# A change to a kernel

A Trainium2 kernel in raw Bass. Each change is traced through the code before it is run; then its result is given, and at the end why.

## The inputs

From the reference program:

~~~python
D_MODEL = 1024
BATCH = 1
SEQ = 256
DEPTH = 2
HEAD_DIM = 64
HGRN_WIDTH = D_MODEL // 4
HGRN_HEADS = HGRN_WIDTH // HEAD_DIM
HGRN_KEY_DIM = HEAD_DIM
HGRN_VAL_DIM = HEAD_DIM
HGRN_KEY_WIDTH = HGRN_HEADS * HGRN_KEY_DIM
HGRN_CHUNK = 64
ATTN_WIDTH = 3 * D_MODEL // 8
ATTN_HEADS = ATTN_WIDTH // HEAD_DIM
DILATED_PAIRS = ((128, 1), (512, 4), (2048, 16))
ATTN_BLOCK = 128
NUM_BUCKETS = 32
MAX_DISTANCE = 2048
SSM_WIDTH = D_MODEL - HGRN_WIDTH - ATTN_WIDTH
SSM_HEADS = SSM_WIDTH // HEAD_DIM
SSM_GROUPS = 2
SSM_STATE = 128
SSM_CONV = 4
SSM_CHUNK = 64
SSM_CONV_CH = SSM_WIDTH + 2 * SSM_GROUPS * SSM_STATE
MIX_WIDTH = HGRN_WIDTH + ATTN_WIDTH + SSM_WIDTH
IN_SIZES = (HGRN_KEY_WIDTH, HGRN_KEY_WIDTH, HGRN_WIDTH, HGRN_WIDTH, ATTN_WIDTH, ATTN_WIDTH, ATTN_WIDTH, SSM_WIDTH, SSM_CONV_CH, SSM_HEADS)
IN_COLS = 2 * HGRN_KEY_WIDTH + 2 * HGRN_WIDTH + 3 * ATTN_WIDTH + SSM_WIDTH + SSM_CONV_CH + SSM_HEADS
PEER_HEADS = 8
PEER_NKEYS = 128
PEER_DKEY = 128
def setup_inputs(seed=0):
    out = dict(first_inputs(seed))
    for name, value in second_inputs(seed + 1).items():
        if name != "x":
            out[name + "_2"] = value
    return out
def setup_inputs(seed=0):
    import zlib
    import numpy as np
    out = dict(_drawn_inputs(seed))
    spreads = {}
    factors = {'hgrn_norm_w': 5.056,
     'q_norm_w': 8.0,
     'k_norm_w': 8.0,
     'rel_bias': 2.783,
     'ssm_d': 4.402,
     'ffn_norm_w': 8.0,
     'ret_gn_2': 8.0,
     'sg_ln_2': 8.0,
     'norm_xa_2': 8.0,
     'norm_mem_2': 8.0,
     'norm_ffn_2': 3.745,
     'final_norm_2': 2.852}
    for name, (base, spread) in spreads.items():
        noise = np.random.default_rng([zlib.crc32(name.encode()), seed]).standard_normal(out[name].shape)
        drawn = base * np.exp(spread * noise) if base else spread * noise
        out[name] = jnp.asarray(drawn.astype(out[name].dtype))
    for name, factor in factors.items():
        out[name] = (out[name] * factor).astype(out[name].dtype)
    return out
~~~

## The kernel

This version passes the check below. Parts that the changes do not touch are left out, as marked.

~~~python
from collections import defaultdict
from contextlib import ExitStack, contextmanager
import numpy as np
import concourse.bass as bass
from concourse import mybir
ALU = mybir.AluOpType
ACT = mybir.ActivationFunctionType
AX = mybir.AxisListType
F32 = mybir.dt.float32
F32R = mybir.dt.float32r
U32 = mybir.dt.uint32
F16 = mybir.dt.float16
I32 = mybir.dt.int32
P = 128
T = 256
D = 1024
TT = T // P
KD = D // P
DEPTH = 2
EPS = 1e-6
NEG = -1e30
BIG = 3e38
HEAD = 64
HG_HEADS, AT_HEADS, SS_HEADS = 4, 6, 6
HG_W, AT_W, SS_W = HG_HEADS * HEAD, AT_HEADS * HEAD, SS_HEADS * HEAD
GROUPS = 2
CONV_CH = SS_W + 2 * GROUPS * 128
CONV_TILES = CONV_CH // P
IN1 = 4 * HG_W + 3 * AT_W + SS_W + CONV_CH + SS_HEADS
BUCKETS, MAX_DISTANCE = 32, 2048
REL = T + P - 1
NKEYS, TOPK, PEER_HEADS = 128, 16, 8
HC = PEER_HEADS * 2
CHUNK = 64
SPANS = [32, 16, 8, 4, 2, 1]
MASKED = [16, 8, 4, 2, 1]
TINY = 1e-36
BLOCKS = NKEYS // 2
GROUP = 8
GROUPS_OF_TOKENS = T // GROUP
GATE_BANKS = (0, 2)
GATE_SCALE = 2.0 ** 14
FEW = GROUP // 2
SUMS = T // FEW
# ... lines 45 to 50 stand in the diff
LEAD = HELD // 2 - 2
GATE_SPLIT = [LEAD, LEAD + 1]
QUARTER = [6 + 2 * n for n in range(GROUPS_OF_TOKENS)]
LEAD_SPLIT = [1, 2, 3, 5, 6, 8, 9, 10, 12, 13]
LEAD_LOADS = [2, 0, 1, 3, 5, 4, 6, 7, 8, 9, 10, 12, 11, 13, *GATE_SPLIT]
LEAD_PLACE = {0: (1, 0), 1: (0, 1), 2: (0, 0), 3: (1, 1)}
for _n, _b in enumerate(LEAD_LOADS[4:]):
    LEAD_PLACE[_b] = LEAD_PLACE[_n]
LEAD_PLACE.update((b, ((0, 0), (1, 0), (0, 1))[b % 3]) for b in range(len(LEAD_LOADS), HELD))
LEAD_PLACE.update((b, (b % 2, 0)) for b in range(HELD, HELD + 2))
LOADS = LEAD_LOADS + list(range(len(LEAD_LOADS), HELD + 2))
LEAD_SLOTS = 5
FIRST_TURN = GATE_SPLIT[-1] + 1
OWN_X = FIRST_TURN + 2
TURNS = 2 * (HELD - FIRST_TURN)
TURN_HIGH = [next(s for s in range(GROUPS_OF_TOKENS) if QUARTER[s] >= 4 * (FIRST_TURN - LEAD) - 5 + 2 * n) for n in range(TURNS)]
TURN_LOW = [1] + [min(s + 2, GROUPS_OF_TOKENS) for s in TURN_HIGH[1:]]
LOWS = {"sort_keys0": ((1, 0), (1, 1), (2, 0), (2, 1), (3, 0), (3, 1), (5, 0)), "sort_pairs0": ((5, 1), (6, 0), (6, 1)),
        "sort_keys1": ((8, 0), (8, 1), (9, 0), (9, 1), (10, 0), (10, 1), (12, 0)), "sort_pairs1": ((12, 1), (13, 0), (13, 1))}
OUT_SLOTS = 3
HELD_SLOTS = 4
BACK = {15 + 2 * k: k for k in range(8)}
IN2 = 3 * 256 + 2 * 256 + 2 * 512 + 512 + 3 * D
RET_HEADS, RET_V = 4, 128
D_FF = 2816
KF = D_FF // P
HYBRID_BLOCKS = [
    ("w_in", 0, KD, 0, 512), ("w_in", 0, KD, 512, 256), ("w_in", 0, KD, 768, 512), ("w_in", 0, KD, 1280, 512),
    ("w_in", 0, KD, 2560, 512), ("w_in", 0, KD, 3072, 390), ("w_in", 0, KD, 1792, 512), ("w_in", 0, KD, 2304, 256),
    ("w_out", 0, KD, 0, 512), ("w_out", 0, KD, 512, 512),
    ("peer_w_query", 0, KD, 0, 512), ("peer_w_query", 0, KD, 512, 512),
]
MIX_ORDER = [(8, 0), (8, 1), (9, 0), (9, 1), (8, 2), (8, 3), (9, 2), (9, 3)]
FRONT = [(j, n) for j, block in enumerate(HYBRID_BLOCKS[:8]) for n in range(2 if block[4] == 256 else 4)] + MIX_ORDER
QUERY_ORDER = [(10, 0), (10, 1), (11, 0), (11, 1), (10, 2), (10, 3), (11, 2), (11, 3)]
FRONT += QUERY_ORDER
FRONT_SLOTS = 6
EARLY, LATE = range(4), range(4, CONV_TILES)
HI_SLOTS, RAW_SLOTS, CHUNK_SIZE = 4, 8, 1024
PAIR_ORDER = ((0, 0), (1, 0), (0, 1), (1, 1), (2, 0), (2, 1))
def second_chunks():
    def keys(l, pair):
        return [((l, "k", pair, n), "xa_k_2", l, 4 * n, 4, 256 * pair, 256) for n in range(2)]
    def values(l, half):
        return [((l, "v", half, n), "xa_v_2", l, 2 * n, 2, 512 * half, 512) for n in range(4)]
    chunks = []
    for l in range(DEPTH):
        def columns4(tag, src, c0):
            chunks.extend(((l, *tag, n), src, l, 4 * n, 4, c0, 256) for n in range(2))
        def rows2(tag, src, n, c0):
            chunks.append(((l, *tag), src, l, 2 * n, 2, c0, 512))
        if l:
            chunks.extend(keys(l, 2) + keys(l, 3))
        for pair, n in PAIR_ORDER:
            chunks.append(((l, "s", pair, n), "w_in_2", l, 4 * n, 4, 256 * pair, 256))
        for j in MIXED:
            for n in range(4):
                rows2(("s", j, n), "w_in_2", n, 768 + 512 * (j - MIXED[0]))
        for half in range(2):
            rows2(("a", half, 0), "w_a_out_2", 0, 512 * half)
            for n in range(2):
                rows2(("b", half, n), "w_b_out_2", n, 512 * half)
            rows2(("c", half, 0), "w_c_out_2", 0, 512 * half)
        for half, n in ((0, 0), (0, 1), (1, 0), (1, 1), (0, 2), (0, 3), (1, 2), (1, 3)):
            rows2(("o", half, n), "w_o_2", n, 512 * half)
        chunks.extend(values(l, 0) if l else [c for pair in range(4) for c in keys(l, pair)])
        for h in range(4):
            columns4(("q", h), "xa_q_2", 256 * h)
        chunks.extend(values(l, 1) if l else values(l, 0) + values(l, 1))
# ... lines 120 to 146 left out
for _name, _n in [("attn_norm", KD), ("ffn_norm", KD), ("mix_norm", KD), ("q_norm", 1), ("k_norm", 1),
# ... lines 148 to 151 left out
for _name, _n in [("norm_mix", KD), ("norm_xa", KD), ("norm_mem", KD), ("norm_ffn", KD), ("ret_gn", 4),
                  ("conv_w", 6), ("sg_b", 4), ("sg_ln", 256), ("sg_w", 512)]:
    SECOND_PARAMS[_name] = (sum(n for _, n in SECOND_PARAMS.values()), _n)
N_SECOND = sum(n for _, n in SECOND_PARAMS.values())
N_SPAR = -(-N_SECOND // 16) * 16
N_Z3 = -(-2 * (T + 2) // 16) * 16
N_COMMON = 3 * P + 16
N_HYBRID_CONST = 2 * (T + P) + REL + len(MASKED) * P
N_SECOND_CONST = 4 * (T + P) + 2 * TT * 32 + P
N_PHASE_CONST = max(N_HYBRID_CONST, N_SECOND_CONST)
class Steps:
    def __init__(self, before=None):
# ... lines 164 to 217 left out
            if back and loop == shared[-1]:
                value -= back * per
        assert value > 0, (counted, loops, value)
        unit = 16 if counted.startswith("dma") else 1
        total = value * unit
        for i, per in moving:
            total = i * (per * unit) + total
        return semaphore, total
    def at(self, name, back=0):
        if self.steps.known is None:
            return self.steps.semaphores["dma_start"], 1
        marks = self.steps.known.marks
        if self.named(name) in marks:
            return self.value(*marks[self.named(name)], back)
        last = [f"{name}@hybrid{DEPTH - 1}"]
        return self.value(*marks[next(k for k in (name, *last) if k in marks)], back)
    def mine(self, lag=0):
        loops = [(loop, base[self.own_name]) for loop, _, base in self.path]
        return self.value(self.own_name, loops, self.counts[self.own_name] - lag)
def constants():
    p = np.arange(P)[:, None]
    common = np.zeros((P, N_COMMON), np.float32)
    common[:, 0:P] = np.eye(P)
    common[:, P:2 * P] = np.eye(P)[::-1]
    common[:, 2 * P:3 * P] = np.arange(P)[None]
    common[:, 3 * P:3 * P + 16] = np.arange(16)[None]
    def times(delta):
        n = (delta <= 128).astype(int) + (delta % 4 == 0) + (delta % 16 == 0)
        n = np.where(delta >= 0, n, 0)
        return np.where(n > 0, np.log(np.maximum(n, 1)), NEG).astype(np.float32)
    hybrid = np.zeros((P, N_HYBRID_CONST), np.float32)
    s = np.arange(T)[None]
    hybrid[:, 0:T] = times(P + p - s)
    hybrid[:, T:T + P] = times(p - s[:, :P])
    hybrid[:, T + P:2 * T + P] = np.where(s >= p, 0, NEG)
    hybrid[:, 2 * T + P:2 * (T + P)] = np.where(s[:, :P] >= p, 0, NEG)
    dist = np.maximum(T - 1 - np.arange(REL), 0)
    exact = BUCKETS // 2
    d = np.maximum(dist, 1).astype(np.float32)
    large = exact + (np.log(d / exact) / np.log(MAX_DISTANCE / exact) * (BUCKETS - exact)).astype(np.int32)
    bucket = np.where(dist < exact, dist, np.minimum(large, BUCKETS - 1))
    hybrid[0:BUCKETS, 2 * (T + P):2 * (T + P) + REL] = np.arange(BUCKETS)[:, None] == bucket[None]
    t = np.arange(P)[None]
    for n, span in enumerate(MASKED):
        at = 2 * (T + P) + REL + n * P
        hybrid[:, at:at + P] = (p // (2 * span) == t // (2 * span)) & (p // span % 2 == 0) & (t // span % 2 == 1)
    second = np.zeros((P, N_SECOND_CONST), np.float32)
    gamma = 1.0 - np.exp2(-5.0 - np.arange(RET_HEADS))
    for h in range(RET_HEADS):
        at = h * (T + P)
        full = np.where(s >= p, np.exp(np.log(gamma[h]) * np.maximum(s - p, 0)), 0) * 64 ** -0.5
        second[:, at:at + T] = full
        second[:, at + T:at + T + P] = full[:, :P]
    at = 4 * (T + P)
    inv = np.float32(10000.0) ** (-np.arange(32, dtype=np.float32) / np.float32(32))
    angle = (np.arange(T, dtype=np.float32)[:, None] * inv[None].astype(np.float32)).reshape(TT, P, 32)
    second[:, at:at + 64] = np.cos(angle).transpose(1, 0, 2).reshape(P, 64)
    second[:, at + 64:at + 128] = np.sin(angle).transpose(1, 0, 2).reshape(P, 64)
    second[:, at + 128:] = s[:, :P] >= p
    return {"common": common, "hybrid_const": hybrid, "second_const": second}
def build(nc, dram, out, steps):
    ctx = ExitStack()
    with ctx:
        def sb(name, shape, dt=F32):
            return ctx.enter_context(nc.sbuf_tensor(name, shape, dt))
        for name in ("vector", "scalar", "tensor", "pool", *(f"dma_w{n}" for n in range(RAW_SLOTS)), "dma_down0", "dma_down1", "dma_up0",
                     "dma_up1", "dma_start", "dma_const", "dma_params", "dma_bias_out", "dma_bias_in", "dma_out", "dma_spill", "dma_front0", "dma_front1", "dma_back", *(f"dma_late{n}" for n in range(STAGES))):
            steps.semaphores[name] = ctx.enter_context(nc.semaphore(name))
        X = sb("x_res", [P, TT, D])
# ... lines 287 to 297 stand in the diff
        HPAR = sb("hybrid_params", [P, N_HYBRID])
        LB = sb("lower", [P, 16])
        STAT = sb("stat", [P, 128])
        with nc.sbuf_tensor("one_hot", [P, 3072], F32) as ONE:
            pass
        with nc.sbuf_tensor("hot_keys", [P, 2, 2, GROUP, P], F16) as HOT_KEYS, \
                nc.sbuf_tensor("hot_second0", [P, 2, GROUP, P], F16) as HOT2_EVEN:
            pass
# ... lines 306 to 316 stand in the diff
            pass
        sb("odd_room", [P, 2 * GROUP * P])
        with nc.sbuf_tensor("hk_both", [P, GROUPS_OF_TOKENS, 2, GROUP, 2], F16) as HK_BOTH, \
                nc.sbuf_tensor("gate_parts", [P, GROUPS_OF_TOKENS, 2, GROUP, 2], F16) as PARTS:
# ... lines 321 to 327 stand in the diff
                return second.enter_context(nc.sbuf_tensor(name, shape, dt))
# ... lines 329 to 351 stand in the diff
        PS = ctx.enter_context(nc.psum_tensor("ps", [P, 8, 512], F32))
        IDENT, FLIP = COMMON[:, 0:P], COMMON[:, P:2 * P]
        ONES = LB[:, 4:5]
        IOTA, IOTA16 = COMMON[:, 2 * P:3 * P], COMMON[:, 3 * P:3 * P + 16]
        bias_rows = nc.dram_tensor("bias_rows", [AT_HEADS, REL], F32, kind="Internal").ap()
        bias_full = nc.dram_tensor("bias_full", [P, AT_HEADS * (T + P)], F32, kind="Internal").ap()
        late_gates = nc.dram_tensor("late_gates", [P, T * 64], F32, kind="Internal").ap()
        mem_next = nc.dram_tensor("mem_next", [P, KD * T], F32, kind="Internal").ap()
        def carve(start, *sizes):
            pieces = []
            for n in sizes:
                pieces.append(ARENA[:, start:start + n])
                start += n
            assert start <= 32768, start
            return pieces, start
        def split(ap, pattern, **sizes):
            return ap.rearrange(pattern, **sizes)
        (SCR_,), after_scr = carve(0, TT * D)
        SCR = split(SCR_, "p (t d) -> p t d", t=TT)
        (HQ, FS, HV, KEY, QKN, U, XB, XC), score_at = carve(
            after_scr, 2 * T, 2 * T, TT * HG_W, 2 * T, TT * 768, TT * 1792, CONV_TILES * (T + 3), CONV_TILES * T)
        HQ, FS, KEY = (split(a, "p (c t) -> p c t", c=2) for a in (HQ, FS, KEY))
        HV, QKN, U = (split(a, "p (t n) -> p t n", t=TT) for a in (HV, QKN, U))
        XB, XC = (split(a, "p (c t) -> p c t", c=CONV_TILES) for a in (XB, XC))
        (SCORE, PT, XDT, XSK, SZ), mix_at = carve(score_at, AT_HEADS * (T + P), AT_HEADS * 3 * P, *[TT * SS_W] * 3)
        PT = split(PT, "p (h k t) -> p h k t", h=AT_HEADS, k=3)
        QKSQ = score_at + AT_HEADS * (T + P)
        heads_at = mix_at + TT * D + AT_HEADS * (T + P) + 6 * T + T + TT * 64 + AT_HEADS * T + 6 * T
        QKSQ, HEADS, HEADS_SQ = (ARENA[:, a:a + n] for a, n in ((QKSQ, 1536), (heads_at, 512), (heads_at + 512, 512)))
        XDT, XSK, SZ = (split(a, "p (t n) -> p t n", t=TT) for a in (XDT, XSK, SZ))
        decayed, end = carve(score_at + AT_HEADS * (T + P), *[2 * T] * 8)
        assert end <= mix_at
        W128, W64 = (split(a, "p (c n s) -> p c n s", c=2, s=CHUNK) for a in decayed[0:2])
        LOGF = decayed[0]
        DECAYED = {span: decayed[2 + n] for n, span in enumerate(SPANS)}
        (MIX, BIAS, DT, DC, CD, HANK, QKT, SUM, RISE, GRAM, CROSS, RESET, DIAGONAL, ROOT), _ = carve(
            mix_at, TT * D, AT_HEADS * (T + P), 6 * T, T, TT * 64, AT_HEADS * T, 6 * T, 2 * T, 2 * T, 4 * T, 2 * T, 2 * T,
            TT * P, T)
        MIX = split(MIX, "p (t d) -> p t d", t=TT)
        DT = split(DT, "p (k t) -> p k t", k=6)
        CD = split(CD, "p (t n) -> p t n", t=TT)
        HANK = split(HANK, "p (h i) -> p h i", h=AT_HEADS)
        QKT = split(QKT, "p (c t) -> p c t", c=6)
        SCORE1, BIAS1 = (split(a[:, 0:AT_HEADS * T], "p (h s) -> p h s", h=AT_HEADS) for a in (SCORE, BIAS))
        SCORE0, BIAS0 = (split(a[:, AT_HEADS * T:], "p (h s) -> p h s", h=AT_HEADS) for a in (SCORE, BIAS))
        DEC = split(SCORE, "p (h s) -> p h s", h=SS_HEADS)
        SQUARES = BIAS[:, 0:TT * SS_W].rearrange("p (t n) -> p t n", t=TT)
        (PQ, SC, SC2, CAND, EQ, TOPV, TOPI, TOPF, BESTI, KI, KF_, BESTV, OFF), end = carve(
            after_scr, PEER_HEADS * T, TT * HC * P, HC * P, *[PEER_HEADS * 256] * 2, *[HC * TOPK] * 3, P,
            2 * P, 2 * P, TT * P, TT * P)
        assert end <= GATES
        PQ = split(PQ, "p (h t) -> p h t", h=PEER_HEADS)
        SC = split(SC, "p (t c n) -> p t c n", t=TT, c=HC)
        CAND, CAND2 = (split(a, "p (h n) -> p h n", h=PEER_HEADS) for a in (CAND, SC2))
        SC2 = split(SC2, "p (c n) -> p c n", c=HC)
        TOPV, TOPF = (split(a, "p (c k) -> p c k", c=HC) for a in (TOPV, TOPF))
        TOPI = split(TOPI.bitcast(U32), "p (c k) -> p c k", c=HC)
        BESTV, OFF = (split(a, "p (t n) -> p t n", t=TT) for a in (BESTV, OFF))
        BESTI = BESTI.bitcast(U32)
        packed, at = [], 0
        for n in (8, 8, 4, 2, 2):
            packed.append(split(EQ[:, at:at + HC * n].bitcast(U32), "p (c w) -> p c w", w=n))
            at += HC * n
        ODD, PAIR, WORD, ACROSS, WITHIN = packed
        CHOSEN = split(EQ[:, at:at + 6 * 2 * P].bitcast(U32), "p (n c k) -> p n c k", n=6, c=2)
        KI = split(KI.bitcast(U32), "p (c n) -> p c n", c=2)
        KF_ = split(KF_, "p (c n) -> p c n", c=2)
# ... lines 419 to 425 stand in the diff
        MEMX, MEM_NEXT = GT[:, 0:TT * D], GT[:, TT * D:2 * TT * D]
        FF_DIAGONAL, FF_ROOT = MT[:, 0:TT * P], MT[:, TT * P:TT * P + T]
        QX, SX, PTX = QKVG[:, 0:KD * T], GT[:, 0:TT * 4 * T], GT[:, TT * 4 * T:2 * TT * 4 * T]
        ABC, RT, R = DM[:, 0:4 * T], SCR_[:, 2 * T:6 * T], QKR
        MEMX, MV, MER = (split(a, "p (t n) -> p t n", t=TT) for a in (MEMX, MV, MER))
        MT, MK, MEM_NEXT, QX = (split(a, "p (k t) -> p k t", k=KD) for a in (MT, MK, MEM_NEXT, QX))
        ABC, QKT2, RT = (split(a, "p (c t) -> p c t", c=4) for a in (ABC, QKT2, RT))
        Z3, YA = (split(a, "p (c t) -> p c t", c=2) for a in (Z3[:, 0:2 * (T + 2)], YA))
        QKR_FLAT = QKR
        QKVG, ZG, GT, QKR, R, VN, YC = (split(a, "p (t n) -> p t n", t=TT) for a in (QKVG, ZG, GT, QKR, R, VN, YC))
        DM = split(DM, "p (h s) -> p h s", h=RET_HEADS)
        WSM = split(WSM, "p (g n) -> p g n", g=4)
        SX = split(SX, "p (h t m) -> p h t m", h=4, t=TT)
        PTX = split(PTX, "p (h k t) -> p h k t", h=4, k=TT)
        SILU, FF = (split(SCR_[:, n * D:(n + 1) * D], "p (b n) -> p b n", b=2) for n in range(2))
        def spar(name, a=0, b=None):
            o, n = SECOND_PARAMS[name]
            return SPAR[:, o + a:o + (n if b is None else b)]
        def hpar(name, a=0, b=None):
            o, n = HYBRID_PARAMS[name]
            return HPAR[:, o + a:o + (n if b is None else b)]
        def ring(j, k, w):
            return RING[:, j % 2, 0:k * w].rearrange("p (k w) -> p k w", k=k)
        block = ctx.enter_context(nc.Block())
        def weight_block(sp, blocks, tag, l, j):
            name, k0, k, c0, w = blocks[j]
            if j >= 2:
                sp.e.wait_ge(*sp.at(f"{tag}{j - 2}_mm"))
            for half in range(2):
                kk = k // 2
                first = half * kk
                view = ring(j, k, w)[:, first:first + kk, :]
                cols = COLUMNS[name]
                ap = bass.AP(tensor=dram[name].tensor, offset=l * (D * cols) + (k0 + first) * P * cols + c0,
                             ap=[[cols, P], [P * cols, kk], [1, w]])
                sp.e.dma_start(view, ap).then_inc(*sp.count(f"{tag}{j}_in" if half else None, f"dma_w{j % 2}"))
        def front_shape(j):
            w = HYBRID_BLOCKS[j][4]
            return (4, w) if w == 256 else (2, w)
        def front_raw(j, n, of):
            k, w = front_shape(j)
            return of[:, 4 * (j % 2) + n, 0:k * w].rearrange("p (k w) -> p k w", w=w)
        def front_hi(j, n):
            slot = FRONT.index((j, n)) % FRONT_SLOTS
            k, w = front_shape(j)
            return (OUT_LO, OUT_HI)[slot // 3][:, slot % 3, 0:k * w].rearrange("p (k w) -> p k w", w=w)
        def split_block(sp, l, j, n):
            before = next((i for i in range(j - 2, -1, -2) if (i, n) in FRONT), None)
            if before is not None:
                sp.e.wait_ge(*sp.at(f"h{before}c{n}_mm"))
            name, _, _, c0, w = HYBRID_BLOCKS[j]
            k, cols, slot = front_shape(j)[0], COLUMNS[name], 4 * (j % 2) + n
            ap = bass.AP(tensor=dram[name].tensor, offset=l * (D * cols) + k * n * P * cols + c0,
                         ap=[[cols, P], [P * cols, k], [1, w]])
            sp.e.dma_start(front_raw(j, n, RAW), ap).then_inc(*sp.count(f"h{j}c{n}_in", f"dma_w{slot}"))
        def front_high(a, *chunks):
            for j, n in chunks:
                g = FRONT.index((j, n))
                a.e.wait_ge(*a.at(f"h{j}c{n}_in"))
                if g >= FRONT_SLOTS:
                    a.e.wait_ge(*a.at("h{}c{}_mm".format(*FRONT[g - FRONT_SLOTS])))
                a.e.activation(front_hi(j, n), front_raw(j, n, RAW), ACT.Copy).then_inc(*a.count(f"h{j}c{n}_hi"))
        def front_low(v, *chunks):
            for j, n in chunks:
                v.e.wait_ge(*v.at(f"h{j}c{n}_hi"))
                v.e.tensor_tensor(front_raw(j, n, RAW_LO), front_raw(j, n, RAW), front_hi(j, n).bitcast(F32), ALU.subtract) \
                    .then_inc(*v.count(f"h{j}c{n}_lo"))
        def front_chunk(pe, j, n, tag, x, free=()):
            k, w = front_shape(j)
# ... lines 495 to 499 left out
            last = KD // k - 1
# ... lines 501 to 519 left out
        def turn_of(b, j):
            return 2 * (b - FIRST_TURN) + j
        def turn_place(n):
            return (n + 1 - TURNS) % 3
        def turn_free(n):
            if n < 3 and turn_place(n) == 0:
                last = max(2 * i + j for i in range(len(LEAD_SPLIT)) for j in range(2) if (2 * i + j) % LEAD_SLOTS == 1)
                return f"act_half{LEAD_SPLIT[last // 2]}{last % 2}"
            if n < 3:
                return f"act_mm{[i for i in LEAD_LOADS if LEAD_PLACE[i] == (1, 1)][-1]}"
            return f"act_half{FIRST_TURN + (n - 3) // 2}{(n - 3) % 2}"
        def lead_slot(b, j):
            if b >= FIRST_TURN:
                return (OUT_LO[:, 1, :], RAW_LO[:, 6, :], RAW_LO[:, 7, :])[turn_place(turn_of(b, j))]
            if b == 0:
                return FIRST_HI[:, j, :]
            if b in GATE_SPLIT:
                return (GATE_HI0, GATE_HI1, GATE_HI2)[(2 * (b - LEAD) + j) % 3][:, :]
            n = (2 * LEAD_SPLIT.index(b) + j) % LEAD_SLOTS
            return (OUT_LO[:, n, :] if n < OUT_SLOTS else OUT_HI[:, n - OUT_SLOTS + 1, :])
        def lead_slot_free(b, j):
            if b >= FIRST_TURN:
                return turn_free(turn_of(b, j))
            if b == 0:
                return "ht"
            if b in GATE_SPLIT:
                n = 2 * (b - LEAD) + j - 3
                return f"act_half{LEAD + n // 2}{n % 2}" if n >= 0 else "h11_mm"
            n = 2 * LEAD_SPLIT.index(b) + j - LEAD_SLOTS
            return f"act_half{LEAD_SPLIT[n // 2]}{n % 2}" if n >= 0 else "h11_mm"
        def lead_raw(b, j, of):
            slot, part = LEAD_PLACE[b]
            return of[:, 4 * slot + 2 * part + j, :]
        def lead_high(a, b, js=(0, 1)):
            a.e.wait_ge(*a.at(f"down_in{b}"))
            for j in js:
                a.e.wait_ge(*a.at(lead_slot_free(b, j)))
                a.e.activation(lead_slot(b, j), lead_raw(b, j, RAW), ACT.Copy).then_inc(*a.count(f"lead_hi{b}{j}"))
        def lead_low(e, b, j):
            e.e.wait_ge(*e.at(f"lead_hi{b}{j}"))
            e.e.tensor_tensor(lead_raw(b, j, RAW_LO), lead_raw(b, j, RAW), lead_slot(b, j).bitcast(F32), ALU.subtract) \
                .then_inc(*e.count(f"lead_lo{b}{j}"))
        def lead_lows(p, sort):
            p.e.wait_ge(*p.at(sort))
            for b, j in LOWS[sort]:
                lead_low(p, b, j)
        def place_taken(b):
            users = [i for i in LOADS[:LOADS.index(b)] if LEAD_PLACE[i] == LEAD_PLACE[b]]
            slot, part = LEAD_PLACE[b]
            return f"act_mm{users[-1]}" if users else f"h{10 + slot}c{2 * part + 1}_mm"
        def held_block(sp, b, l):
            slot, part = LEAD_PLACE[b]
            ap = bass.AP(tensor=dram["peer_down"].tensor, offset=l * (NKEYS * NKEYS * D) + b * (2 * P * D),
                         ap=[[D, P], [P * D, 2], [1, D]])
            view = RING[:, slot, 2 * D * part:2 * D * (part + 1)].rearrange("p (j n) -> p j n", j=2)
            sp.e.dma_start(view, ap).then_inc(*sp.count(f"down_in{b}", f"dma_{'up' if part else 'down'}{slot}"))
        def peer_block(sp, which, b, slot, l, name=None):
            n = 2 * D
            if which == "down":
                ap = bass.AP(tensor=dram["peer_down"].tensor, offset=l * (NKEYS * NKEYS * D) + b * (2 * P * D),
                             ap=[[D, P], [P * D, 2], [1, D]])
                view = RING[:, slot, 0:n].rearrange("p (j n) -> p j n", j=2)
            else:
                ap = bass.AP(tensor=dram["peer_up"].tensor, offset=l * (NKEYS * NKEYS * D) + b * (2 * D),
                             ap=[[NKEYS * D, P], [1, n]])
                view = RING[:, slot, n:2 * n]
            sp.e.dma_start(view, ap).then_inc(*sp.count(name, f"dma_{which}{slot}"))
        def held_up(sp, l, b, j, landed):
            ap = bass.AP(tensor=dram["peer_up"].tensor, offset=l * (NKEYS * NKEYS * D) + b * (2 * D) + j * D,
# ... lines 589 to 595 stand in the diff
            return bass.AP(tensor=whole.tensor, offset=whole.offset,
                           ap=[whole.ap[0], [late - early, 2], [64, GROUP], [1, 64]])
        def gate_sums(n):
            bank = GATE_BANKS[n % 2]
            return PS[:, bank:bank + 2, :].rearrange("p b (k h n) -> p h (b k) n", k=FEW, h=2)
        def raw(which, slot):
            return RING[:, slot, 0:2 * D] if which == "down" else RING[:, slot, 2 * D:4 * D]
        def act_bank(b):
            return 4 + b % 2
        def act_of(b):
            return ARENA[:, GATES + 512 * b:GATES + 512 * (b + 1)]
        def out_slot(b, j):
            return (2 * b + j + 2) % OUT_SLOTS
        def out_slot_free(b, j):
            n = 2 * b + j - OUT_SLOTS
            return f"out_mm{n // 2}{n % 2}"
        def held_slot(b):
            return HELD_HI[:, b % HELD_SLOTS, :]
        def up_raw(b, j):
            return RING[:, b % 2, (2 + j) * D:(3 + j) * D]
        def enter_add(v, s, t, half):
            v.e.wait_ge(*v.at(f"out_last{t}{half}@hybrid{s - 1}"))
            x = X[:, t, half * 512:(half + 1) * 512]
            v.e.tensor_tensor(x, PS[:, 2 * t + half, :], x, ALU.add).then_inc(*v.count(f"x{t}{half}@in{s}"))
        def enter_turn(pe, s, t, half):
            pe.e.wait_ge(*pe.at(f"x{t}{half}@in{s}" if s else "start_in"))
            for k in range(4):
                m = pe.e.transpose(PS[:, 4 + 2 * t + half, k * P:(k + 1) * P],
                                   X[:, t, half * 512 + k * P:half * 512 + (k + 1) * P], IDENT)
            m.then_inc(*pe.count(f"t{t}{half}@in{s}"))
        def enter_scaled(v, s, weight, t, half):
            v.e.wait_ge(*v.at(f"t{t}{half}@in{s}"))
            w = weight[:, 4 * half:4 * half + 4].unsqueeze(2).broadcast_to([P, 4, P])
            v.e.tensor_tensor(HT[:, 4 * half:4 * half + 4, t * P:(t + 1) * P],
                              PS[:, 4 + 2 * t + half, :].rearrange("p (k n) -> p k n", k=4), w, ALU.mult) \
                .then_inc(*v.count(f"m{t}{half}@in{s}"))
        def enter_high(a, s, half):
            for t in range(TT):
                o = (slice(None), slice(4 * half, 4 * half + 4), slice(t * P, (t + 1) * P))
                a.e.wait_ge(*a.at(f"m{t}{half}@in{s}"))
                a.e.activation(HT_HI[o], HT[o], ACT.Copy).then_inc(*a.count(f"h{t}{half}@in{s}"))
        def enter_low(v, s, t, half):
            o = (slice(None), slice(4 * half, 4 * half + 4), slice(t * P, (t + 1) * P))
            v.e.wait_ge(*v.at(f"h{t}{half}@in{s}"))
            v.e.tensor_tensor(HT_LO[o], HT[o], HT_HI[o].bitcast(F32), ALU.subtract).then_inc(*v.count(f"l{t}{half}@in{s}"))
        def enter_squares(a, s, half):
            for t in range(TT):
                o = slice(half * 512, (half + 1) * 512)
                a.e.wait_ge(*a.at(f"x{t}{half}@in{s}" if s else "start_in"))
                a.e.activation(SCR[:, t, o], X[:, t, o], ACT.Square, accum_out=STAT[:, 44 + 2 * half + t:45 + 2 * half + t]) \
                    .then_inc(*a.count(f"in{s}_sq{t}{half}"))
        def enter_root(v, s, diagonal):
            norm_rstd(v, f"in{s}")
            for t in range(TT):
                v.e.tensor_scalar(diagonal[:, t * P:(t + 1) * P], IDENT, STAT[:, 54 + t:55 + t], None, ALU.mult) \
                    .then_inc(*v.count(f"diagonal@in{s}" if t else None))
        def root_rows(pe, s, diagonal):
            pe.e.wait_ge(*pe.at(f"diagonal@in{s}"))
            pe.e.matmul(PS[:, 4, 0:T], ONES.broadcast_to([P, P]), diagonal, start=True, stop=True) \
                .then_inc(*pe.count(f"rows@in{s}"))
        def root_table(a):
            a.e.wait_ge(*a.mine())
            a.e.activation(STAT[:, 63:64], COMMON[:, 0:1], ACT.Sqrt).then_inc(*a.count())
        def spin(pe, n, bank):
            for _ in range(n):
                pe.e.matmul(PS[:, bank, 0:T], IDENT, COMMON[:, 0:T], start=True, stop=True)
        def product(pe, tag, blocks, j, kind, src, bank, free=(), first=True, last=True):
            _, _, k, _, w = blocks[j]
            pe.e.wait_ge(*pe.at(f"{tag}{j}_in"))
# ... lines 665 to 705 left out
        def hybrid_pool(p):
            for l in p.layers("hybrid", DEPTH):
# ... lines 708 to 731 left out
                for n in range(GROUPS_OF_TOKENS):
                    p.e.wait_ge(*p.at(f"gates{n}"))
                    p.e.dma_start(late_gates[:, n * GROUP * 64:(n + 1) * GROUP * 64], ARENA[:, late_stage(n):late_stage(n) + GROUP * 64]) \
                        .then_inc(*p.count(f"late_out{n}", f"dma_late{n % STAGES}"))
                if l + 1 < DEPTH:
                    hybrid_params(p, l + 1)
                else:
                    p.e.dma_start(KEYS[:, 0:KD], bass.AP(tensor=dram["second_par"].tensor, offset=SECOND_PARAMS["norm_mix"][0],
                                                         ap=[[N_SECOND, P], [1, KD]])) \
                        .then_inc(*p.count(f"params@in{DEPTH}", "dma_params"))
        def hybrid_scalar(a, l):
# ... lines 743 to 931 left out
            def gates_out(n):
                if n >= STAGES:
                    a.e.wait_ge(*a.at(f"late_out{n - STAGES}"))
                a.e.wait_ge(*a.at(f"sum{n}"))
                a.e.activation(gates_of(n), gate_sums(n), ACT.Copy, scale=1.0 / GATE_SCALE).then_inc(*a.count(f"gates{n}"))
            def acts_out(s):
                for b in range(LEAD, HELD):
# ... lines 939 to 959 left out
            def held_high(b):
                up_high(b, 0)
                if b < STAGES:
                    a.e.wait_ge(*a.at(f"late_out{GROUPS_OF_TOKENS - STAGES + b}"))
# ... lines 964 to 969 left out
            for b in range(LEAD, HELD):
                if 4 * (b - LEAD) + 3 > QUARTER[GROUPS_OF_TOKENS - 2]:
                    act_out(b)
            for b in range(HELD):
                if b + 1 < HELD:
                    held_high(b + 1)
                if b in (HELD - 7, HELD - 4):
                    slot = int(b == HELD - 4)
                    a.e.wait_ge(*a.at("out_mm151"))
                    a.e.wait_ge(*a.at(f"down_in{HELD + slot}"))
                    high("down", slot, f"down_hi_first{slot}")
            a.e.wait_ge(*a.at("up_first0"))
            a.e.wait_ge(*a.at(f"out_mm{HELD - 5}1"))
# ... lines 983 to 1025 left out
        def hybrid_tensor(pe, l):
# ... lines 1027 to 1229 left out
            def sums(n):
# ... lines 1231 to 1233 left out
                for k in range(GROUP):
# ... lines 1235 to 1238 left out
            def act_quarter(b, q):
# ... lines 1240 to 1243 left out
                for kc in range(4 * first, 4 * first + 4):
                    m = pe.e.matmul(PS[:, act_bank(b), j * T:(j + 1) * T],
                                    lead_raw(b, j, RAW)[:, kc * P:(kc + 1) * P], HT[:, kc, :],
                                    start=kc == 0, stop=kc == KD - 1)
                if q == 3:
                    m.then_inc(*pe.count(f"act_mm{b}"))
            def passes_quarter(b, q):
# ... lines 1251 to 1256 left out
                for kc in range(4 * first, 4 * first + 4):
                    o = slice(kc * P, (kc + 1) * P)
                    x_hi, x_lo = (LEAD_X_HI, LEAD_X_LO) if b < OWN_X else (HT_EXPERT, HT_LO)
                    for n, (w, x) in enumerate(((hi, x_hi), (hi, x_lo), (lo, x_hi))):
                        m = pe.e.matmul(PS[:, act_bank(b), j * T:(j + 1) * T], w[:, o], x[:, kc, :],
                                        start=kc == 0 and n == 0, stop=kc == KD - 1 and n == 2)
# ... lines 1263 to 1285 left out
            for n in range(4 * (HELD - LEAD)):
# ... lines 1287 to 1290 left out
            for b in range(HELD):
# ... lines 1292 to 1304 left out
            def act_in_parts(b):
                for j in range(2):
                    for kc in range(KD):
                        o = slice(j * D + kc * P, j * D + (kc + 1) * P)
                        passes = ((DOWN_HI, HT_EXPERT), (DOWN_HI, HT_LO), (DOWN_LO, HT_EXPERT))
                        for n, (w, x) in enumerate(passes):
                            m = pe.e.matmul(PS[:, 4 + b, j * T:(j + 1) * T], w[:, b, o], x[:, kc, :],
                                            start=kc == 0 and n == 0, stop=kc == KD - 1 and n == 2)
# ... lines 1313 to 1382 left out
        def hybrid_vector(v, l):
# ... lines 1384 to 1707 left out
            v.e.tensor_tensor(HT[:, :, :], HT[:, :, :], ROOT.unsqueeze(1).broadcast_to([P, KD, T]), ALU.mult).then_inc(*v.count("ht"))
# ... lines 1709 to 1722 left out
            def hot(n):
                def both(ap):
                    return ap.rearrange("p c j k -> p (c j) k").unsqueeze(2).broadcast_to([P, 2 * GROUP, P // 2, 2])
                numbers = NUMBERS[:, :].rearrange("p (a b) -> p a b", b=2).unsqueeze(1).broadcast_to([P, 2 * GROUP, P // 2, 2])
# ... lines 1727 to 1735 left out
                v.e.tensor_tensor(HOT2[n % 2][:, :, :, :].rearrange("p c j (a b) -> p c j a b", b=2),
                                  mask.unsqueeze(1).broadcast_to([P, 2, GROUP, P // 2, 2]),
                                  PARTS[:, n, :, :, :].unsqueeze(3).broadcast_to([P, 2, GROUP, P // 2, 2]), ALU.mult) \
                    .then_inc(*v.count(f"hot_low{n}"))
            def fold(n, w):
                act = ARENA[:, GATES + 512 * n:GATES + 512 * (n + w)].rearrange("p (j t) -> p j t", t=T)
# ... lines 1742 to 1755 left out
            def up_low(b, j):
                v.e.wait_ge(*v.at(f"up_hi{b}{j}"))
                if (b, j) == (1, 0):
                    v.e.wait_ge(*v.at(f"act_half{HELD - 1}1"))
# ... lines 1760 to 1774 left out
            for b in range(HELD):
                if b + 1 < HELD:
                    held_low(b + 1)
                if 2 * b + 2 < HELD:
                    fold(2 * b + 2, 2)
                if b in (HELD - 7, HELD - 4):
                    slot = int(b == HELD - 4)
# ... lines 1782 to 1922 left out
        def choice_gates(v):
# ... lines 1924 to 1941 left out
            for t in range(TT):
                v.e.wait_ge(*v.at(f"hk_t{t}"))
                o = slice(t * (P // GROUP), (t + 1) * (P // GROUP))
                def grouped(c):
                    return PS[:, t, c * P:(c + 1) * P].rearrange("p (g j) -> p g j", j=GROUP).unsqueeze(3) \
                        .broadcast_to([P, P // GROUP, GROUP, 2])
# ... lines 1948 to 1969 left out
        def split_scalar(a, g):
            a.e.wait_ge(*a.at(f"c{g}_in"))
            if g >= HI_SLOTS:
                a.e.wait_ge(*a.at(f"c{g - HI_SLOTS}_mm"))
            a.e.activation(W_HI[:, g % HI_SLOTS, :], RAW[:, g % RAW_SLOTS, :], ACT.Copy).then_inc(*a.count(f"c{g}_hi"))
        def split_vector(v, g):
            v.e.wait_ge(*v.at(f"c{g}_hi"))
            v.e.tensor_tensor(RAW_LO[:, g % RAW_SLOTS, :], RAW[:, g % RAW_SLOTS, :],
                              W_HI[:, g % HI_SLOTS, :].bitcast(F32), ALU.subtract).then_inc(*v.count(f"c{g}_lo"))
        def wide(ap):
            return ap.rearrange("p k t -> p (k t)")
        def norm_squares(a, tag, ready, only=None, to=SCR):
# ... lines 1982 to 2050 left out
        def low_piece(v, tag, t, half, to=HT_LO):
# ... lines 2052 to 2055 left out
        def norm_low(v, tag, banks, weight, to=HT_LO):
# ... lines 2057 to 2112 left out
        def second_scalar(a):
# ... lines 2114 to 2136 left out
            for l in range(DEPTH):
                if l == 0:
# ... lines 2139 to 2149 left out
                    state["g"] = HI_SLOTS
# ... lines 2151 to 2305 left out
        def second_tensor(pe):
            HEAD_IN = (HT_HI, HT_LO)
            def channels(key, bank, x=HEAD_IN, free=(), between=None):
# ... lines 2309 to 2312 left out
                hi, lo = chunk_view(g, 256, W_HI[:, g % HI_SLOTS, :]), chunk_view(g, 256, RAW_LO[:, g % RAW_SLOTS, :])
# ... lines 2314 to 2322 left out
            def tokens(key, bank, k0, first, last, x=HEAD_IN, free=(), first_half=None):
# ... lines 2324 to 2327 left out
                hi, lo = chunk_view(g, 512, W_HI[:, g % HI_SLOTS, :]), chunk_view(g, 512, RAW_LO[:, g % RAW_SLOTS, :])
# ... lines 2329 to 2562 left out
        def branch(pe, l, tag, half, n, bank, first, last, x, free):
# ... lines 2564 to 2567 left out
            hi, lo = chunk_view(g, 512, W_HI[:, g % HI_SLOTS, :]), chunk_view(g, 512, RAW_LO[:, g % RAW_SLOTS, :])
# ... lines 2569 to 2575 left out
        def second_vector(v):
# ... lines 2577 to 2615 left out
            def mem_scaled(l, to, name):
                for t, half in PIECES:
                    v.e.wait_ge(*v.at(f"mem_t{t}{half}"))
                    w = MEMW[:, l * KD + 4 * half:l * KD + 4 * half + 4].unsqueeze(2).broadcast_to([P, 4, P])
# ... lines 2620 to 2628 left out
            for l in range(DEPTH):
                if l == 0:
                    s, weight = DEPTH, KEYS[:, 0:KD]
# ... lines 2632 to 2896 left out
        def _(eng):
# ... lines 2898 to 2905 left out
            for l in sp.layers("hybrid", DEPTH):
# ... lines 2907 to 2916 left out
                for b in LOADS:
                    sp.e.wait_ge(*sp.at(place_taken(b)))
                    held_block(sp, b, l)
                    if b == HELD - 1:
# ... lines 2921 to 2923 left out
                    if b == HELD:
                        for j in range(2):
                            sp.e.wait_ge(*sp.at(f"act_half{HELD - 2 + j}{1 - j}"))
                            held_up(sp, l, 1, j, f"dma_w{6 + j}")
                for b in range(2, HELD):
# ... lines 2929 to 2931 left out
                    if b - 2 in BACK:
                        k, n = BACK[b - 2], GATES // len(BACK)
                        if k == 0:
                            sp.e.wait_ge(*sp.at(f"fold{HELD - 1}"))
                            for late in range(GROUPS_OF_TOKENS - STAGES, GROUPS_OF_TOKENS):
                                sp.e.wait_ge(*sp.at(f"late_out{late}"))
                        sp.e.dma_start(ARENA[:, k * n:(k + 1) * n], late_gates[:, k * n:(k + 1) * n]) \
                            .then_inc(*sp.count(f"late_in{k}", "dma_back"))
                for b in range(2):
                    sp.e.wait_ge(*sp.at(f"up_lo{HELD - 2 + b}1"))
                    peer_block(sp, "up", HELD + b, b, l, f"up_first{b}")
# ... lines 2943 to 3006 left out
def layouts(i):
# ... lines 3008 to 3011 left out
    a["peer_down"] = i["peer_down"].reshape(DEPTH, NKEYS, NKEYS, KD, P).transpose(0, 2, 4, 3, 1)
# ... lines 3013 to 3053 left out
~~~

## The check

Each version is built for the chip and then run in the instruction-level simulator with its race detector on. The run must end, and the outputs must be finite and agree with the reference within bounds. A version can fail by a data race, a semaphore race, a deadlock, NaN or inf, wrong values, a read of memory that it has not written, or a refusal by the build. The simulator fills memory that was never written with NaN and refuses most reads of bytes that still belong to an earlier tile.

## Change 1, to the kernel above

~~~diff
--- before.py
+++ after.py
@@ -45,6 +45,7 @@
 STAGES = 4
 GATES = T * NKEYS // 2
 HELD = BLOCKS // 2
+LATE_AT = GATES + 512 * HELD + 16
 REACH = [(0, 0, 1, 16), (16, 1, 3, 8), (40, 4, 4, 4), (56, 8, 8, 1)]
 REACHED = 64
 PROB_BANKS = (4, 5, 6, 7, 2)
@@ -287,11 +288,13 @@
         with nc.sbuf_tensor("h_t", [P, KD, T], F32) as HT:
             pass
         HT_LO = sb("h_t_lo", [P, KD, T], F32R)
+        sb("before_ring", [P, 8])
         with nc.sbuf_tensor("ring_lo", [P, RAW_SLOTS, CHUNK_SIZE], F32R) as RAW_LO:
             pass
         RING = sb("ring", [P, 2, 4096])
         RAW = RING[:, :, :].rearrange("p a (b n) -> p (a b) n", n=CHUNK_SIZE)
         COMMON = sb("common_sb", [P, N_COMMON])
+        sb("before_phase", [P, 8])
         with nc.sbuf_tensor("h_t_expert", [P, KD, T], F32R) as HT_EXPERT:
             pass
         PHASE = sb("phase_sb", [P, max(N_PHASE_CONST, KD * T)])
@@ -306,11 +309,13 @@
         with nc.sbuf_tensor("out_hi", [P, OUT_SLOTS, D], F32R) as OUT_HI:
             pass
         with ExitStack() as second:
-            second.enter_context(nc.sbuf_tensor("before_ya", [P, 3 * 512], F32))
+            second.enter_context(nc.sbuf_tensor("before_ya", [P, 3 * 512 + 8], F32))
             YA_HI = second.enter_context(nc.sbuf_tensor("ya_hi", [P, 2, T], F32R))
         GELU = sb("gelu", [P, 2, 512])
+        sb("before_coef", [P, 8])
         COEF_HI, COEF_LO = sb("coef_hi", [P, 2, 512], F32R), sb("coef_lo", [P, 2, 512], F32R)
         KEYS = sb("keys", [P, P])
+        sb("behind_keys", [P, 8])
         with nc.sbuf_tensor("out_lo", [P, OUT_SLOTS, D], F32R) as OUT_LO:
             pass
         with nc.sbuf_tensor("hot_second1", [P, 2, GROUP, P], F16) as HOT2_ODD:
@@ -321,7 +326,8 @@
             pass
         sb("parts_room", [P, 4 * T])
         HOT2 = (HOT2_EVEN, HOT2_ODD)
-        with nc.sbuf_tensor("arena", [P, 32768 + STAGES * GROUP * 64], F32) as ARENA:
+        sb("before_arena", [P, 8])
+        with nc.sbuf_tensor("arena", [P, LATE_AT + STAGES * GROUP * 64], F32) as ARENA:
             pass
         with ExitStack() as second:
             def over(name, shape, dt=F32R):
@@ -329,23 +335,28 @@
             BRANCH_LO = over("branch_lo", [P, KD, T])
             over("before_mem", [P, N_SPAR], F32)
             MT_HI, MT_LO = over("mt_hi", [P, KD, T]), over("mt_lo", [P, KD, T])
-            over("before_w", [P, 2 * KD * T], F32)
+            over("before_w", [P, 2 * KD * T + 8], F32)
             W_HI = over("w_hi", [P, HI_SLOTS, CHUNK_SIZE])
+            over("behind_w", [P, 8], F32)
             FF_HI, FF_LO = over("ff_hi", [P, KF, T]), over("ff_lo", [P, KF, T])
             over("before_branch", [P, 4112], F32)
             BRANCH_HI = over("branch_hi", [P, 6, T])
         sb("arena_gates", [P, GATES])
         with nc.sbuf_tensor("held_lo", [P, HELD, 512], F32R) as HELD_LO:
             pass
-        with nc.sbuf_tensor("before_gate_hi", [P, 17 * 512], F32), nc.sbuf_tensor("gate_hi0", [P, D], F32R) as GATE_HI0, \
+        with nc.sbuf_tensor("before_gate_hi", [P, 17 * 512 + 8], F32), nc.sbuf_tensor("gate_hi0", [P, D], F32R) as GATE_HI0, \
+                nc.sbuf_tensor("before_lead_x", [P, 8], F32), \
                 nc.sbuf_tensor("lead_x_hi", [P, KD, T], F32R) as LEAD_X_HI, nc.sbuf_tensor("lead_x_lo", [P, KD, T], F32R) as LEAD_X_LO, \
-                nc.sbuf_tensor("first_hi", [P, 2, D], F32R) as FIRST_HI:
+                \
+                nc.sbuf_tensor("before_first", [P, 8], F32), nc.sbuf_tensor("first_hi", [P, 2, D], F32R) as FIRST_HI:
             pass
+        sb("before_down", [P, 8])
         DOWN_HI, DOWN_LO = sb("down_hi", [P, 2, 2 * D], F32R), sb("down_lo", [P, 2, 2 * D], F32R)
         UP_HI, UP_LO = sb("up_hi", [P, 2, 2 * D], F32R), sb("up_lo", [P, 2, 2 * D], F32R)
+        with nc.sbuf_tensor("gate_hi1", [P, D], F32R) as GATE_HI1, nc.sbuf_tensor("gate_hi2", [P, D], F32R) as GATE_HI2:
+            pass
+        sb("before_h_t_hi", [P, 8])
         with nc.sbuf_tensor("held_hi", [P, HELD_SLOTS, 512], F32R) as HELD_HI:
-            pass
-        with nc.sbuf_tensor("gate_hi1", [P, D], F32R) as GATE_HI1, nc.sbuf_tensor("gate_hi2", [P, D], F32R) as GATE_HI2:
             pass
         HT_HI = sb("h_t_hi", [P, KD, T], F32R)
         NUMBERS = sb("numbers", [P, P], F16)
@@ -419,7 +430,7 @@
         HKR = ONE[:, 0:TT * 3 * P].rearrange("p (t c n) -> p t c n", t=TT, c=3)
         G = split(ARENA[:, 0:GATES], "p (t n) -> p t n", t=T)
         (SPAR, _, MT, MK, MV, _, Z3, YA, QKVG, ZG, GT, MER, QKR, QKT2, DM, MEMW), _ = carve(
-            after_scr, N_SPAR, KD * T, KD * T, KD * T, TT * D, HI_SLOTS * CHUNK_SIZE, N_Z3, 2 * T, TT * 1536,
+            after_scr, N_SPAR, KD * T, KD * T, KD * T, TT * D, HI_SLOTS * CHUNK_SIZE + 16, N_Z3, 2 * T, TT * 1536,
             TT * 512, TT * 3 * D, TT * D, TT * 512, 4 * T, 4 * (T + P), DEPTH * KD)
         FINAL = ARENA[:, after_scr + N_SPAR:after_scr + N_SPAR + D]
         WSM, VN, YC = (ONE[:, n * 512:(n + 1) * 512] for n in range(3))
@@ -589,7 +600,7 @@
                          ap=[[NKEYS * D, P], [1, D]])
             sp.e.dma_start(up_raw(b, j), ap).then_inc(*sp.count(f"up_in{b}{j}", landed))
         def late_stage(n):
-            return 32768 + (n % STAGES if n >= STAGES else n - STAGES) * GROUP * 64
+            return LATE_AT + (n % STAGES if n >= STAGES else n - STAGES) * GROUP * 64
         def gates_of(n):
             early, late = n * GROUP * 64, late_stage(n)
             whole = ARENA[:, early:early + 1]
~~~

### Trace

1. The hunks in order. (a) `LATE_AT = GATES + 512 * HELD + 16` = 16384 + 16384 + 16 = 32784. (b) Pads of 8 floats go before RING/RAW_LO and before PHASE/HT_EXPERT. (c) `before_ya` grows by 8, and pads go before COEF_HI and behind KEYS. (d) A pad goes before ARENA, whose size becomes LATE_AT + 2048 = 34832. (e) In the second overlays, `before_w` gains 8 and `behind_w` 8 is added. (f) `before_gate_hi` gains 8, and pads enter before LEAD_X, FIRST_HI and DOWN_HI. GATE_HI1/2 move ahead of a new pad `before_h_t_hi`, and HELD_HI follows it. (g) The unnamed carve piece gains 16. (h) `late_stage` is based on LATE_AT. No semaphore, wait or PSUM bank changes.

2. Is the text legal? The line holding only a backslash continues the `with` list, and LATE_AT is defined after GATES and HELD. The new tensor names appear once each in the printed lines. The syntax question ends here.

3. Does the space fit? The permanent pads are seven: 56 floats, 224 bytes. The permanent floats are X 2048, HT_LO 2048, RING 8192, COMMON 400, PHASE 2048, LB and STAT 144, GELU/COEF/KEYS 3200, the two rooms 3072, the arena region 34816 and NUMBERS 64. That is 56032 floats, 224128 bytes, before HPAR. Active memory is 229376 bytes, leaving 5248. HPAR's width is in lines left out, so the total cannot be formed. A residual risk stays.

4. Do the overlays in the low part still line up? RAW_LO and RING are both 8192 floats placed after `before_ring`. HT_EXPERT and PHASE are both 2048 after `before_phase`. OUT_LO is 3072 = `odd_room` 2048 + `parts_room` 1024. All three match.

5. Region of ONE, offsets from its start. GELU is 0..1024, COEF_HI 1032..2056, COEF_LO 2056..3080, KEYS from 3080. OUT_HI slots stay at 0, 1024 and 2048. HOT_KEYS is 0..2048 and HOT2_EVEN 2048..3072, so ONE, OUT_HI and the hot tensors keep their mutual positions. YA_HI is at 1544..2056, again exactly COEF_HI's second half.

6. Is OUT_HI slot 2 hit too early, since COEF_HI[:,1] now covers its first 8 floats? If the held phase uses OUT_HI, `out_slot` gives (31,0) slot 1 and (31,1) slot 2. COEF_LO[:,0] already lies in slot 2. COEF_HI[:,1] appears to serve the odd block, the one after the first streamed block, and so would come later. The writers are in lines left out, so this is only probable.

7. Arena tail. `arena_gates` is 0..16384 and `before_down` 16384..16392. DOWN_HI is 16392..20488, DOWN_LO ..24584, UP_HI ..28680, UP_LO ..32776. `before_h_t_hi` is 32776..32784 and HT_HI 32784..34832. HELD_HI also starts at 32784. ARENA ends at 34832, the same place. HELD_LO still starts at 16384, so HELD_LO[b] equals `act_of(b)`.

8. Late stages. n = 4..31 use 32784 + 512*(n % 4), which is exactly HELD_HI slot n % 4. `held_high` waits on `late_out{28+b}` for b < 4, which is the slot's last user. For n = 0..3 the stages are 30736, 31248, 31760 and 32272, the last ending at 32784. The step `late - early` is 30736 for n = 0 and for n = 4..7, below the 16-bit limit the Trainium skill gives in its SBUF page.

9. Stage 3 (32272..32784) now meets GATE_HI1 (32776..33800) in 8 floats. Can it overwrite live weights? GATE_HI1 serves n % 3 == 1, only (14,1), read in quarters 2 and 3. Assuming `sums(3)` is issued at QUARTER[3] = 12, as the schedule indicates, it comes later on the tensor queue, and `gates_out(3)` waits on `sum3`. Matmuls complete in program order, by the Trainium skill's TensorE page. GATE_HI2 (33800..34824) serves (15,0), quarters 4 and 5, before stage 4 at quarter 14. Its first write waits on `h11_mm`, as does GATE_HI1's. That order protects them.

10. Lead buffers against acts. GATE_HI0 is 25096..26120, touching act 19 by 8 floats (act 19 starts at 26112). LEAD_X_HI is 26128..28176, reaching act 23. LEAD_X_LO is 28176..30224, reaching act 27. FIRST_HI is 30232..32280, reaching act 31. Each newly touched act is later than those touched before. GATE_HI0's last reader is block 15, LEAD_X's is block 17 (`b < OWN_X` = 18), FIRST_HI's is block 0. An act of index 19 or more comes from later matmuls. Act 16 ends at 25088, below GATE_HI0.

11. Lead buffers against the front carve. Adding up gives mix_at = 19733, DIAGONAL 32149..32405 and ROOT 32405..32661. FIRST_HI ends at 32280, inside DIAGONAL as its old end 32256 was, and it waits on `ht`, which follows ROOT. ROOT itself is untouched.

12. Acts 28..31 now meet stages shifted by 16. `gates_out(n)` waits on `late_out{n-4}`, so the scalar queue has seen late_out0..3 by n = 7. Act 28 belongs to quarters 56..59, long after.

13. DOWN writes into HELD_LO. DOWN_HI[0] reaches HELD_LO[4] and DOWN_HI[1] HELD_LO[8], both covered by `out_mm151`. DOWN_LO[1], 22536..24584, now enters HELD_LO[16] (24576), which `out_mm151` does not cover. At b = 28 the vector engine has passed `held_low(29)`, behind `up_hi290`. With three slots, `out_slot_free(29,0)` is n = 55, `out_mm271`, well past block 16. The wait inside `up_high` is left out, but the slot scheme calls for it.

14. UP_LO[0], 28680..30728, enters HELD_LO[28] (30720), past the printed `out_mm271`. The load `up_first0` waits on `up_lo301`. That follows `up_hi301`, whose slot is free at n = 58, `out_mm290`. Block 28 is done before the load starts. UP_LO[1] ends at 32776, below HELD_HI. UP_HI[1] ends at 28680, within HELD_LO[24].

15. Second phase. MV ends at 11056, W_HI is 11064..15160, inside the piece 11056..15168, and `behind_w` ends at 15168. FF_HI starts there with Z3, and FF_LO ends at 26432. `before_branch` ends at 30544 and BRANCH_HI is 30544..32080, exactly DM. MEMW ends at 32096, below the assert's 32768. MEMX (20304..22352) meets the same DOWN slots as before: DOWN_HI[1] and DOWN_LO[0].

16. Weighing. Every printed overlay pair stays matched, and the small new crossings fall on buffers whose readers precede. The riskiest new access is UP_LO[0] over HELD_LO[28], closed by `sp.e.wait_ge(*sp.at(f"up_lo{HELD - 2 + b}1"))` together with `out_slot_free`. Left over are the unseen COEF waits (a race) and HPAR's size (a refusal). The forecast is a pass.

Verdict before the run: it passes the check (chance of passing: 80 in 100).

### Result

The version passed the check. It also gave the right result on a Trainium2 chip.

## Why change 1 passed

A near version failed with a data race:

~~~text
RaceCondition: Single-core race (core 0)
WRITE(held_hi) without proper synchronization with prior op READ(arena) that updates dma_late1 to 128, but this WRITE only waited on dma_late1 >= 112. The prior op is SDMA packets on SWDGE queue 0 (qPoolDynamic) engines 0,1,2,3,4,5,6,7,8,9,10,11,12,13,14,15 (#34 on engine 0).
Prior Instruction I-1517 :  PL DMACopy wait:S[scalar]>=273 out=[dt.float32@late_gates_set+14848:[[16384, 128], [1, 512]]] in=[dt.float32@arena_set+33280:[[34816, 128], [1, 512]]] queue=qPoolDynamic mode=Copy oob_is_err=True cce_op=AluOpType.bypass single_packet=False ant_dge_precooked=False  update:S[dma_late1]+=16
[cut]
~~~

From that version to this one:

~~~diff
--- before.py
+++ after.py
@@ -46,4 +46,5 @@
 GATES = T * NKEYS // 2
 HELD = BLOCKS // 2
+LATE_AT = GATES + 512 * HELD + 16
 REACH = [(0, 0, 1, 16), (16, 1, 3, 8), (40, 4, 4, 4), (56, 8, 8, 1)]
 REACHED = 64
@@ -327,5 +328,5 @@
         HOT2 = (HOT2_EVEN, HOT2_ODD)
         sb("before_arena", [P, 8])
-        with nc.sbuf_tensor("arena", [P, 32768 + STAGES * GROUP * 64], F32) as ARENA:
+        with nc.sbuf_tensor("arena", [P, LATE_AT + STAGES * GROUP * 64], F32) as ARENA:
             pass
         with ExitStack() as second:
@@ -600,5 +601,5 @@
             sp.e.dma_start(up_raw(b, j), ap).then_inc(*sp.count(f"up_in{b}{j}", landed))
         def late_stage(n):
-            return 32768 + (n % STAGES if n >= STAGES else n - STAGES) * GROUP * 64
+            return LATE_AT + (n % STAGES if n >= STAGES else n - STAGES) * GROUP * 64
         def gates_of(n):
             early, late = n * GROUP * 64, late_stage(n)
~~~

`held_high(b)` fills HELD_HI slot b after waiting, among the spills, only on `late_out{GROUPS_OF_TOKENS - STAGES + b}`, the last spill of late stage b. So slot b may touch stage b and no stage whose last spill is unawaited.

The pads `before_down` and `before_h_t_hi` put HELD_HI 16 floats later, at arena offset 32784. `LATE_AT = GATES + 512 * HELD + 16` is also 32784, so slot b and stage b coincide again at 32784 + 512b, and the wait is exact.

The near version kept 32768 as the stage base. Its message shows the spill reading `arena_set+33280`, which is 32768 + 512, stage 1, into `late_gates_set+14848`, which is 29 * 512, so `late_out29`. That is the eighth increment of dma_late1, 128. HELD_HI slot 0 spans 32784..33296 and shares 16 floats, 33280..33296, with that stage. `held_high(0)` waits for `late_out28`. The 112 fits the earlier `late_out25` wait in `gates_out(29)`. The message does not name the slot; slot 0 is the likely writer.

The rule comes from the code's waits and the message. The Trainium skill's DMA page adds that only the full semaphore count shows a DMA has finished. Harm from the near version on a chip: not run.

The trace in hindsight. Step 8 decided it: stage n % 4 equals the HELD_HI slot, so each wait matches its bytes. Step 16 ranked UP_LO[0] over HELD_LO[28] as riskiest instead.

Step 3 is false in "leaving 5248": the 56032 floats omit its own seven pads. 224128 + 224 = 224352 bytes, which is 5024 below the 229376 active bytes, before HPAR and whatever is reserved. It also passed over the skill's SBUF page, which gives about 208 KiB (212992 bytes) usable; the printed sum exceeds that, yet the version built and ran.

Steps 6, 9, 13 and 14 leaned on left-out lines (COEF writers, the quarter schedule, waits in `up_high`). The passing run settles the COEF race and HPAR space doubts for the checker; the chip run gave right values.

To carry over. When pads move a buffer that overlays DMA staging slots, recompute both starts and check that each slot still meets only the stage whose last completion its writer awaits; 16 floats of skew is enough to race.
